# A change to a kernel

A Trainium2 kernel in raw Bass. Each change is traced through the code before it is run; then its result is given, and at the end why.

## The inputs

From the reference program:

~~~python
D_MODEL = 1024
BATCH = 1
SEQ = 256
DEPTH = 1
GRID_W = 64
CTX_LEN = 256
DA_HEADS = 4
DA_HEAD_DIM = 64
DA_V_DIM = 2 * DA_HEAD_DIM
DA_WIDTH = DA_HEADS * DA_V_DIM
HG_HEADS = 4
HG_HEAD_DIM = 128
HG_WIDTH = HG_HEADS * HG_HEAD_DIM
MIX_WIDTH = DA_WIDTH + HG_WIDTH
IN_WIDTH = 3 * DA_WIDTH + 5 * HG_WIDTH
SPLITS = (DA_WIDTH, 2 * DA_WIDTH, 3 * DA_WIDTH, 3 * DA_WIDTH + HG_WIDTH,
          3 * DA_WIDTH + 2 * HG_WIDTH, 3 * DA_WIDTH + 3 * HG_WIDTH, 3 * DA_WIDTH + 4 * HG_WIDTH)
CTX_KV_END = 3 * DA_WIDTH + 3 * HG_WIDTH
CTX_SPLITS = (DA_WIDTH, 2 * DA_WIDTH, 2 * DA_WIDTH + HG_WIDTH, 2 * DA_WIDTH + 2 * HG_WIDTH)
CHUNK = 64
Q_BLOCK = 128
N_EXPERTS = 16
CAPACITY_FACTOR = 2
EXPERT_FF = 1024
ROPE_THETA = 10000.0
NORM_EPS = 1e-6
DEPTH_2 = 2
N_MIXERS = 2
MLA_HEADS = 8
QK_NOPE = 128
QK_ROPE = 64
V_DIM = 128
Q_LORA = 256
KV_LORA = 128
MLA_WIDTH = MLA_HEADS * V_DIM
MLA_IN_WIDTH = Q_LORA + KV_LORA + QK_ROPE + MLA_WIDTH
ROPE_AXIS_DIM = QK_ROPE // 2
def setup_inputs(seed=0):
    out = dict(first_inputs(seed))
    for name, value in second_inputs(seed + 1).items():
        if name != "x":
            out[name + "_2"] = value
    return out
def setup_inputs(seed=0):
    import zlib
    import numpy as np
    out = dict(_drawn_inputs(seed))
    spreads = {}
    factors = {'norm_post_ffn': 3.835,
     'da_lambda_k2': 3.493,
     'ctx_2': 5.718,
     'norm_g_2': 8.0,
     'b_ada_2': 4.955,
     'mla_g_qa_2': 8.0,
     'mla_w_qup_2': 2.975,
     'mla_g_kva_2': 8.0,
     'final_g_2': 2.882}
    for name, (base, spread) in spreads.items():
        noise = np.random.default_rng([zlib.crc32(name.encode()), seed]).standard_normal(out[name].shape)
        drawn = base * np.exp(spread * noise) if base else spread * noise
        out[name] = jnp.asarray(drawn.astype(out[name].dtype))
    for name, factor in factors.items():
        out[name] = (out[name] * factor).astype(out[name].dtype)
    return out
~~~

## The kernel

This version passes the check below. Parts that the changes do not touch are left out, as marked.

~~~python
from contextlib import ExitStack
import numpy as np
import concourse.bass as bass
from concourse import mybir
ALU = mybir.AluOpType
ACT = mybir.ActivationFunctionType
F32 = mybir.dt.float32
U8 = mybir.dt.uint8
AX = mybir.AxisListType.X
P = 128
D = 1024
J = D // P
T = 256
TB = T // P
TN = 512
HEADS = 4
# ... lines 17 to 19 left out
LAMBDA_INIT = 0.8 - 0.6 * float(np.exp(0.0))
EPS = 1e-6
LEVELS = [64, 32, 16, 8, 4, 2, 1]
MH = 8
NOPE, ROPE, QL, KVL = 128, 64, 256, 128
# ... lines 25 to 28 left out
def f32_constants():
    s = np.arange(P)
    out, at = [], {}
    def put(name, a):
        a = np.asarray(a, np.float32).reshape(P, -1)
        at[name] = (sum(x.shape[1] for x in out), a.shape[1])
# ... lines 35 to 70 left out
    out.append(np.eye(P, dtype=bool))
    return np.concatenate(out, 1).astype(np.float32)
CONST, CONST_AT = f32_constants()
N_CONST = CONST.shape[1]
# ... lines 75 to 86 left out
class Steps:
    def __init__(self, eng, own, reached):
        self.eng, self.own, self.reached, self.last = eng, own, reached, None
    def did(self, ins, sem=None):
        s = sem or self.own
        self.reached[s.name] = self.reached.get(s.name, 0) + 1
        ins.then_inc(s, 1)
        self.last = (s, self.reached[s.name])
    def settle(self):
        self.eng.wait_ge(*self.last)
def block_program(nc, a, out):
    ctx = ExitStack()
    with ctx:
        sems = {}
        def sem(name):
            if name not in sems:
                sems[name] = ctx.enter_context(nc.semaphore(name))
            return sems[name]
        def sb(name, n, parts=P, dt=F32):
            return ctx.enter_context(nc.sbuf_tensor(name, [parts, n], dt))
# ... lines 107 to 113 left out
        small = sb("small", 256)
        xres = sb("xres", TB * D)
        hT = sb("hT", J * 2 * T)
        pair = sb("pair", 2 * TB * D)
        ctxb, tmpb = pair[:, 0:TB * D], pair[:, TB * D:]
        qT = sb("qT", HEADS * T)
        kT = sb("kT", HEADS * 2 * T)
        vda = sb("vda", 2 * TB * TN)
        gates = sb("gates", 2 * 1024 + 2 * 1040)
        qh = sb("qh", HEADS * T)
        ilat = sb("ilat", TB * TN)
        smat = sb("smat", HEADS * T)
# ... lines 126 to 130 left out
        junk = sb("junk", D, dt=mybir.dt.bfloat16)
# ... lines 132 to 159 left out
        def frees(steps, ins, name):
            b, n = turns[name]
            ins.then_inc(freed[b], 1)
            steps.last = (freed[b], n + 1)
# ... lines 164 to 167 left out
        def tile(name, src):
            stream.append((name, src))
        def mod_tile(i):
            l, o = divmod((i - 12) * TN, 3 * D)
# ... lines 172 to 175 left out
        for t in (3, None, 4, None, 6, None, 5, None, None, 1, None, None, 0, None, None, None, None, 2, None, 7):
            if t is None:
# ... lines 178 to 180 left out
        for n, i in enumerate(GATE_MODS):
            if n == 4:
                tile(("kvctx",), wtile(a["mla_w_in_2"][0], QL, KVL + ROPE))
# ... lines 184 to 214 left out
        def last_reader(name):
# ... lines 216 to 218 left out
            if kind == "in":
                return {3: ("zc", 0, TB - 1), 4: ("zc", 1, TB - 1), 6: ("hq", 1), 5: ("i", 2 * TB - 1),
                        1: ("k", HEADS - 1), 0: ("q", 1), 2: ("v", 2 * TB - 1), 7: ("g", TB - 1)}[name[1]]
            return {"out": ("y", TB - 1, name[-1]), "kvctx": ("kvc", TB - 1), "qup": ("qr", MH // 2 - 1),
                    "kvup": ("v2", 2 * TB - 1, 1), "mout": ("y2", TB - 1, name[-1]),
                    "fout": ("y3", TB - 1, name[-1]),
                    "min": {0: ("pa", TB - 1), 1: ("g2", 1), 2: ("g2", 3)}.get(name[-1]),
                    "fin": {0: ("fz", TB - 1, 0), 1: ("fz", TB - 1, 1), 2: ("fg", 1), 3: ("fg", 3)}.get(name[-1])}[kind]
# ... lines 227 to 242 left out
        xr3 = xres[:, :].rearrange("p (b d) -> p b d", b=TB)
        cx3 = ctxb[:, :].rearrange("p (b d) -> p b d", b=TB)
        tm3 = tmpb[:, :].rearrange("p (b d) -> p b d", b=TB)
        lfc = [ctxb[:, d * 1024:(d + 1) * 1024] for d in range(2)]
        kc = [tmpb[:, d * 1024:(d + 1) * 1024] for d in range(2)]
        gb, zb = xbuf[0], ebuf[1]
        q3 = qT[:, :].rearrange("p (h t) -> p h t", h=HEADS)
        k3 = kT[:, :].rearrange("p (h t) -> p h t", h=HEADS)
        v3 = vda[:, :].rearrange("p (b n) -> p b n", b=2 * TB)
        kg = [gates[:, d * 1024:(d + 1) * 1024] for d in range(2)]
        Bc = [gates[:, 2048 + d * 1040:2048 + (d + 1) * 1040].rearrange("p (h t) -> p h t", t=130) for d in range(2)]
        colof = lambda n: cols[:, ROWS[n][0]:ROWS[n][0] + ROWS[n][1]]
        act_cols = [act32[:, l * 256:(l + 1) * 256].rearrange("p (j m) -> p j m", j=J) for l in range(2)]
        ssq = small[:, 0:8]
        rr = small[:, 8:16]
        lbc = small[:, 16:24]
        omlb = small[:, 24:32]
        lamc = small[:, 32:33]
        dec = small[:, 40:48]
# ... lines 262 to 270 stand in the diff
        mc = modc[:, :].rearrange("p (s k j) -> p s k j", k=2, j=J)
        MIX, MIXC, FFN, MLA, MLAC, FNO = range(6)
        claim("rows", 0)
        claim("bias_rows", 1)
        for b in range(TB):
            for g in range(2):
                claim(("xT", 0, b, g), 2 + g)
        for i in FIRST_MODS:
            claim(("mod", i), i)
            claim(("modT", i), 4 + i)
        pb = [0]
        def pclaim(name):
            claim(name, pb[0] % 4)
            pb[0] += 1
        def claim_gate(d):
            for hp in range(2):
# ... lines 287 to 362 left out
        for b in range(TB):
            for h in range(HEADS):
# ... lines 365 to 367 left out
        for b in range(TB):
            if b:
                claim(("o", b), 7)
            for h in range(HEADS):
                n = b * HEADS + h
# ... lines 373 to 463 left out
        G = [hT[:, i * D:(i + 1) * D] for i in range(4)]
        post_norm = (state, state1)
        c2 = ctxb[:, :].rearrange("p (b d) -> p b d", b=TB)
# ... lines 467 to 529 left out
        def _(sp):
            sp.dma_start(rows, a["rows"]).then_inc(sem("rows_in"), 16)
            sp.dma_start(xr3, a["x"][0].rearrange("(b p) d -> p b d", p=P)).then_inc(sem("x_in"), 16)
            sp.dma_start(bias_rows, a["bias_rows"]).then_inc(sem("rows_in"), 16)
            for i, (name, src) in enumerate(stream):
# ... lines 535 to 537 left out
                sp.dma_start(slot_view(s, src.shape[1], src.shape[2]), src).then_inc(landed[s], 16)
# ... lines 539 to 546 left out
                sp.dma_start(slot_view(s, J, TN), expert_src(w, 0, n)).then_inc(landed[s], 16)
            with sp.Fori(1, E) as e:
                for s, (w, n) in enumerate(expert_tiles):
                    b = expert_bank[s]
                    sp.wait_ge(filled[b], e + exp_base[b])
                    sp.dma_start(slot_view(s, J, TN), expert_src(w, e, n)).then_inc(landed[s], 16)
            for i, (name, src) in enumerate(late):
                s = slot_of[name]
                if i < LATE_SLOTS:
                    sp.wait_ge(filled[expert_bank[s]], E + exp_base[expert_bank[s]])
                else:
                    wait_filled(sp, last_reader(late[i - LATE_SLOTS][0]))
                sp.dma_start(slot_view(s, src.shape[1], src.shape[2]), src).then_inc(landed[s], 16)
            for b in range(TB):
                sp.wait_ge(sem("result"), b + 1)
                sp.dma_start(out[0].rearrange("(b p) d -> p b d", p=P)[:, b, :], xr3[:, b, :])\
                  .then_inc(sem("stored"), 16)
# ... lines 564 to 570 stand in the diff
                pool.dma_start(lbrow[l][:, :], a["hg_lower_bound"].rearrange("l d n -> l (d n)")[l]
                               .partition_broadcast(P)).then_inc(sem("side_in"), 16)
            for i, n in enumerate(("da_lambda_q1", "da_lambda_k1", "da_lambda_q2", "da_lambda_k2")):
                pool.dma_start(lamrow[:, i * DH:(i + 1) * DH], a[n][0].partition_broadcast(P))\
                    .then_inc(sem("side_in"), 16)
# ... lines 576 to 592 stand in the diff
            with pool.Fori(0, E) as e:
                pool.wait_ge(filled[0], e + exp_base[0])
# ... lines 595 to 604 stand in the diff
                for i, (l, r) in enumerate(terms):
                    ins = pe.matmul(o, l, r, start=start and i == 0, stop=stop and i == len(terms) - 1)
                return ins
            def turn_chunks(name, src, g):
                o = pe_take(pe, name)
                for jj in range(4):
                    j = 4 * g + jj
                    ins = pe.transpose(o[:, jj * P:(jj + 1) * P], src[:, j * P:(j + 1) * P], ident)
                fills(ins, name)
            def mod_product(i):
                w = wait_tile(pe, ("ada", i))
                o = pe_take(pe, ("mod", i))
                for jj in range(2):
                    for q in range(4):
                        j = 2 * q + jj
                        ins = pe.matmul(o[32 * q:32 * q + 32, :], act_cols[i // 12][:, j, :], w[:, j, :],
                                        start=jj == 0, stop=jj == 1)
# ... lines 622 to 699 left out
            for d in range(2):
                pe.wait_ge(sem("kd_ready"), d + 1)
                o = pe_take(pe, ("S", d))
                for h in range(HEADS):
# ... lines 704 to 723 left out
            for h in range(HEADS):
# ... lines 725 to 747 left out
            for d in range(2):
                o = pe_take(pe, ("cross", d))
                q_ = (QF_, QB_)[d]
                for h in range(HEADS):
# ... lines 752 to 762 left out
            for b in range(TB):
                o = pe_take(pe, ("oh", b))
                for h in range(HEADS):
# ... lines 766 to 777 left out
            for s, (x, last) in enumerate(((q3, ("q",)), (k3, ("k",)))):
# ... lines 779 to 798 left out
            def context_product(kind, b=None, g=None):
                if kind == "c2T":
                    pe.wait_ge(sem("c2_normed"), b + 1)
                    turn_chunks(("c2T", b, g), c2[:, b, :], g)
                elif kind == "kvc":
                    w = wait_tile(pe, ("kvctx",), J, KVL + ROPE)
                    for g in range(2):
                        wait_copied(pe, ("c2T", b, g))
                    tokens_out(("kvc", b), w, uT, b, KVL + ROPE)
                else:
                    pe.wait_ge(sem("kvc_normed"), TB)
                    o = pe_take(pe, (kind,))
                    for b in range(TB):
                        src = kvn[:, b, 0:KVL] if kind == "kvcT" else kvn2[:, b, :]
                        ins = pe.transpose(o[:, b * P:(b + 1) * P], src, ident)
                    fills(ins, (kind,))
            da = [(b, h) for b in range(TB) for h in range(HEADS)]
# ... lines 816 to 819 left out
            for n, (b, h) in enumerate(da):
# ... lines 821 to 833 left out
                if h == HEADS - 1:
# ... lines 835 to 891 left out
            def expert(e, last):
# ... lines 893 to 921 left out
                for n in range(2):
                    for b in range(TB):
                        ins = pe.matmul(bank[4 + 2 * b + n][:, :], s_cur[:, b * P:(b + 1) * P], yb[n],
                                        start=False, stop=last)
                        if last:
                            fills(ins, ("f", b, n))
                if not last:
# ... lines 929 to 955 left out
            for b in range(TB):
                pe.transpose(o[:, b * P:(b + 1) * P], kvl[:, b, 0:KVL], ident)
# ... lines 958 to 963 left out
            wkv = wait_tile(pe, ("kvup",), 1, MH * (NOPE + KVL))
# ... lines 965 to 1051 left out
                fills(sum_of(o[:, :], [(z3[:, b, g * P:(g + 1) * P], fft[:, b * TN:(b + 1) * TN])
                                       for b in range(TB)]), ("fa", g))
                if g % 2:
                    m = g // 2
                    wait_copied(pe, ("fa", g - 1))
                    wait_copied(pe, ("fa", g))
                    o = pe_take(pe, ("fb", m))
                    for i in range(2):
                        x = faT[(g - 1 + i) % 4]
                        ins = sum_of(o[:, i * T:(i + 1) * T], [(fft[:, 2 * TN:2 * TN + P], x[:, 0:T]),
                                                               (fft[:, 2 * TN + P:2 * TN + 2 * P], x[:, T:2 * T])])
                    fills(ins, ("fb", m))
            for m in range(4):
                wait_copied(pe, ("fb", m))
            for b in range(TB):
                for n in range(2):
                    tokens_out(("y3", b, n), wait_tile(pe, ("fout", n)), oT3, b)
# ... lines 1069 to 1097 stand in the diff
                    o = wait_filled(act, name)
                    for j in range(4):
                        ins = act.activation(dst[:, j, t0 + b * P:t0 + (b + 1) * P], o[:, j * P:(j + 1) * P],
                                             ACT.Identity, bias=mc[:, s, 0, j:j + 1], scale=mc[:, s, 1, j:j + 1])
                        frees(st, ins, name) if j == 3 else st.did(ins)
            input_norm(0, xr3, "x_in")
            for b in range(TB):
                o = wait_filled(act, ("xT", 0, b, 0))
                frees(st, act.activation(hT3[:, 0:4, b * P:(b + 1) * P],
                                         o[:, :].rearrange("p (j t) -> p j t", j=4), ACT.Copy), ("xT", 0, b, 0))
            def take_mod(i):
                k = mod_turn[i]
                if k >= 2:
                    p = mod_seq[k - 2]
                    wait_filled(act, ("gt" if p in GATE_MODS else "modT", p))
                o = wait_filled(act, ("mod", i))
                frees(st, act.activation(modr_of(i), o[:, :], ACT.Copy), ("mod", i))
# ... lines 1115 to 1120 left out
            st.did(act.activation(lbt[:, 0:16], lbt[:, 0:16], ACT.Exp), sem("lb_exp"))
            act.wait_ge(sem("lbrow_shift"), 1)
            for l in range(2):
                st.did(act.activation(lbrow[l][:, :], lbrow[l][:, :], ACT.Exp), sem("lbrow_exp"))
            act.wait_ge(sem("lam_dot"), 1)
            st.did(act.activation(cf[:, 0:2], cf[:, 0:2], ACT.Exp), sem("lam_exp"))
            for d in range(2):
                for hp in range(2):
                    o = wait_filled(act, ("z", d, hp))
                    frees(st, act.activation(kg[d][:, hp * TN:(hp + 1) * TN], o[:, :], ACT.Exp, scale=-1.0),
                          ("z", d, hp))
                for b in range(TB):
                    o = wait_filled(act, ("zc", d, b))
                    frees(st, act.activation(kc[d][:, b * TN:(b + 1) * TN], o[:, :], ACT.Exp, scale=-1.0),
# ... lines 1135 to 1137 left out
                st.did(act.activation(ebuf[d], kg[d], ACT.Ln), sem("lf_ready"))
                act.wait_ge(sem("fc_ready"), d + 1)
                st.did(act.activation(lfc[d], kc[d], ACT.Ln), sem("lfc_ready"))
# ... lines 1141 to 1144 left out
            for d in range(2):
                for b in range(TB):
                    o = wait_filled(act, ("dsum", d, b))
                    frees(st, act.activation(kd[d][:, b * TN:(b + 1) * TN], o[:, :], ACT.Exp), ("dsum", d, b))
# ... lines 1149 to 1156 left out
            def decays(lo, hi):
                for k in range(lo, hi):
                    act.wait_ge(sem("distance"), k + 1)
                    st.did(act.activation(ebuf[k % 2], ebuf[k % 2], ACT.Exp), sem("decay"))
# ... lines 1161 to 1182 left out
            st.did(act.activation(QF_.rearrange("p (h t) -> p h t", t=P), Bc[0][:, :, 1:P + 1], ACT.Exp))
            kb3 = Bc[1].rearrange("p (h b) t -> p h b t", b=TB)
            kf3 = Bc[0].rearrange("p (h b) t -> p h b t", b=TB)
            st.did(act.activation(KFB[:, TN:2 * TN].rearrange("p (h t) -> p h t", t=P), kb3[:, :, 1, 0:P], ACT.Exp))
            st.did(act.activation(dec[:, 0:4], kf3[:, :, 0, P:P + 1].rearrange("p h t -> p (h t)"), ACT.Exp))
            st.did(act.activation(dec[:, 4:8], kb3[:, :, 1, P:P + 1].rearrange("p h t -> p (h t)"), ACT.Exp),
                   sem("end_decay"))
            act.wait_ge(sem("end_distance"), 1)
            st.did(act.activation(KFB[:, 0:TN], KFB[:, 0:TN], ACT.Exp))
            st.did(act.activation(QB_, QB_, ACT.Exp), sem("end_decay"))
            take_mod(COLUMN_MODS[10])
            for b in range(2 * TB):
                o = wait_filled(act, ("v", b))
                frees(st, act.activation(v3[:, b, :], o[:, :], ACT.Copy), ("v", b))
                if b == 1:
                    take_mod(COLUMN_MODS[11])
            for d in range(2):
                o = wait_filled(act, ("cross", d))
                frees(st, act.activation(XFB[:, d * TN:(d + 1) * TN], o[:, :], ACT.Copy), ("cross", d))
# ... lines 1202 to 1217 stand in the diff
                frees(st, act.activation(zb[:, b * TN:(b + 1) * TN], o[:, :], ACT.Copy), ("g", b))
            da = [(b, h) for b in range(TB) for h in range(HEADS)]
            def da_exp(n):
                b, h = da[n]
                if n >= 2:
                    wait_filled(act, ("aT",) + da[n - 2])
                for i in range(2):
                    act.wait_ge(sem("da_max"), 2 * n + i + 1)
                    o = bank[turns[("s", b, h, i)][0]]
                    c = (2 * n + i) % 4
                    frees(st, act.activation(pbuf[c], o[:, :], ACT.Exp, bias=mx[:, c:c + 1], scale=DH ** -0.5,
                                             accum_out=rs[:, c:c + 1]), ("s", b, h, i))
            def take_context(kind, b=None, g=None):
                if kind == "c2T":
                    o = wait_filled(act, ("c2T", b, g))
                    for jj in range(4):
                        j = 4 * g + jj
                        ins = act.activation(uT[:, j, b * P:(b + 1) * P], o[:, jj * P:(jj + 1) * P], ACT.Identity,
                                             bias=mc[:, MLAC, 0, j:j + 1], scale=mc[:, MLAC, 1, j:j + 1])
# ... lines 1237 to 1245 stand in the diff
                o = wait_filled(act, ("aT", b, h))
                frees(st, act.activation(aTb[n % 2], o[:, :], ACT.Copy), ("aT", b, h))
                if n + 2 < len(da):
# ... lines 1249 to 1258 stand in the diff
            for b in range(TB):
                for g in range(2):
                    o = wait_filled(act, ("mixT", b, g))
                    frees(st, act.activation(mixT[:, 4 * g:4 * g + 4, b * P:(b + 1) * P],
                                             o[:, :].rearrange("p (j t) -> p j t", j=4), ACT.Copy), ("mixT", b, g))
# ... lines 1264 to 1281 stand in the diff
            turned_modulated(("x1T",), h2T, FFN)
            for b in range(TB):
                act.wait_ge(sem("logit_max"), b + 1)
                frees(st, act.activation(aff[:, b, :], bank[turns[("logit", b)][0]][:, 0:E], ACT.Exp,
                                         bias=mx[:, b:b + 1], accum_out=rs[:, b:b + 1]), ("logit", b))
            for j in range(1, J, 2):
                o = wait_filled(act, ("xin", j))
                frees(st, act.activation(xin_all[:, j, :], o[:, :], ACT.Identity, bias=mc[:, FFN, 0, j:j + 1],
                                         scale=mc[:, FFN, 1, j:j + 1]), ("xin", j))
            for e in range(0, E, 2):
                o = wait_filled(act, ("ST", e))
                frees(st, act.activation(s_all[:, e * T:(e + 2) * T], o[:, :], ACT.Copy), ("ST", e))
            with act.Fori(0, E) as e:
                act.wait_ge(filled[0], e + (exp_base[0] + 1))
                act.activation(eg, bank[0][0:64, :], ACT.Exp, scale=-1.0).then_inc(sem("gate_exp"), 1)
                act.wait_ge(filled[1], e + (exp_base[1] + 1))
                act.activation(hmT, bank[1][:, :].rearrange("p (j n) -> p j n", j=4)[:, :, 0:64], ACT.Copy)\
                   .then_inc(freed[1], 1)
                act.wait_ge(filled[2], e + (exp_base[2] + 1))
                act.activation(yb[0], bank[2][:, :], ACT.Copy).then_inc(freed[2], 1)
            for b in range(TB):
                branch_norm("f", b)
            for b in range(TB):
                residual_norm(1, b)
# ... lines 1306 to 1316 stand in the diff
            for m in range(MH // 2):
                o = wait_filled(act, ("qn", m))
                frees(st, act.activation(ctxb[:, m * TN:(m + 1) * TN], o[:, :], ACT.Copy), ("qn", m))
            for m in range(MH // 2):
                o = wait_filled(act, ("qr", m))
                frees(st, act.activation(qraw[:, m * T:(m + 1) * T], o[:, 0:T], ACT.Copy), ("qr", m))
            for h in range(MH):
                o = wait_filled(act, ("kn", h))
                frees(st, act.activation(knT[:, h, :], o[:, :], ACT.Copy), ("kn", h))
            for b in range(2 * TB):
                for g in range(2):
                    o = wait_filled(act, ("v2", b, g))
                    if g == 0:
                        frees(st, act.activation(v2[:, b, 0:TN], o[:, :], ACT.Copy), ("v2", b, g))
            ml = [(h, b) for h in range(MH) for b in range(TB)]
            def mla_exp(n):
# ... lines 1333 to 1335 left out
                frees(st, act.activation(p2[n % 2], bank[turns[("s2",) + ml[n]][0]][:, :], ACT.Exp,
                                         bias=mx[:, n % 2:n % 2 + 1], scale=(NOPE + ROPE) ** -0.5,
                                         accum_out=rs[:, n % 2:n % 2 + 1]), ("s2",) + ml[n])
# ... lines 1339 to 1351 left out
                frees(st, act.activation(z3[:, b, 0:TN], o[:, :], ACT.Copy), ("fz", b, 0))
            for m in range(MH // 2):
                o = wait_filled(act, ("fg", m))
                st.did(act.activation(gates[:, m * TN:(m + 1) * TN], o[:, :], ACT.Exp, scale=-1.0), sem("fg_exp"))
            for g in range(8):
                o = wait_filled(act, ("fa", g))
                frees(st, act.activation(faT[g % 4], o[:, :], ACT.Copy), ("fa", g))
            for b in range(TB):
                residual_norm(3, b)
        @block.vector
        def _(dve):
            st = Steps(dve, sem("dve_step"), reached)
            def step(ins, signal=None):
                st.did(ins, sem(signal) if signal else None)
            def sigmoid_in_place(x, steps=2):
                step(dve.tensor_scalar(x, x, 1.0, None, ALU.add))
# ... lines 1368 to 1375 stand in the diff
            o = wait_filled(dve, "rows")
            frees(st, dve.tensor_copy(cols[:, :], o[:, 0:N_ROWS]), "rows")
            o = wait_filled(dve, "bias_rows")
            frees(st, dve.tensor_copy(biasc, o[:, 0:N_BIAS]), "bias_rows")
            st.settle()
            dve.wait_ge(sem("exp_c"), 1)
            sigmoid_in_place(ecol[:, 0:32])
            for l in range(2):
                for i in range(2):
                    c0 = (2 * l + i) * J
                    ins = dve.tensor_tensor(act_cols[l][:, :, i:i + 1].rearrange("p j m -> p (j m)"),
                                            cols[:, c0:c0 + J], ecol[:, c0:c0 + J], ALU.mult)
                    step(ins, "silu_c") if (l, i) == (1, 1) else step(ins)
            def input_norm(s):
                dve.wait_ge(sem("rstd_in"), s + 1)
                for b in range(TB):
                    c = 2 * s + b
                    step(dve.tensor_scalar((tm3, cx3)[s][:, b, :], (xr3, cx3)[s][:, b, :], rr[:, c:c + 1], None,
                                           ALU.mult), "normed")
            def turned_modulated(tag, dst, s, t0=0):
                for b in range(TB):
                    name = tag + (b, 1)
                    o = wait_filled(dve, name)
                    for j in range(4, 8):
                        ins = dve.tensor_scalar(dst[:, j, t0 + b * P:t0 + (b + 1) * P],
                                                o[:, (j - 4) * P:(j - 3) * P], mc[:, s, 1, j:j + 1],
                                                mc[:, s, 0, j:j + 1], ALU.mult, ALU.add)
# ... lines 1403 to 1409 left out
            def mod_columns(i):
# ... lines 1411 to 1414 left out
                for r, s in enumerate(sets):
                    c0 = (2 * s + k) * J + 4 * half
                    ins = dve.tensor_tensor(modc[:, c0:c0 + 4], v[:, :, r:r + 1].rearrange("p j r -> p (j r)"),
                                            biasc[:, 4 * i:4 * i + 4], ALU.add)
                    frees(st, ins, ("modT", i)) if r == len(sets) - 1 else step(ins)
            def fold(s, norm, signal):
                st.settle()
                step(dve.scalar_tensor_tensor(mc[:, s, 1, :], mc[:, s, 1, :], 1.0, norm, ALU.add, ALU.mult), signal)
# ... lines 1423 to 1429 left out
            for j in range(J):
                step(dve.tensor_scalar(hT3[:, j, 0:T], hT3[:, j, 0:T], mc[:, MIX, 1, j:j + 1], mc[:, MIX, 0, j:j + 1],
                                       ALU.mult, ALU.add), "hT_ready" if j == J - 1 else None)
# ... lines 1433 to 1450 left out
            for i in range(2):
                step(dve.tensor_reduce(cf[:, i:i + 1], lamrow[:, 2 * i * DH:(2 * i + 1) * DH], AX, ALU.add),
                     "lam_dot" if i else None)
            dve.wait_ge(sem("lb_exp"), 1)
            step(dve.tensor_tensor(lbt[:, 16:24], lbt[:, 0:8], lbt[:, 8:16], ALU.add))
# ... lines 1456 to 1460 left out
            step(dve.tensor_scalar(omlb, lbc, -1.0, 1.0, ALU.mult, ALU.add))
            dve.wait_ge(sem("lbrow_exp"), 2)
            step(dve.tensor_tensor(mrow, lbrow[0][:, :], lbrow[1][:, :], ALU.add))
# ... lines 1464 to 1468 left out
            step(dve.tensor_scalar(lbrow[1][:, :], lbrow[0][:, :], -1.0, 1.0, ALU.mult, ALU.add))
# ... lines 1470 to 1472 left out
            step(dve.tensor_scalar(lamc, cf[:, 2:3], -1.0, -LAMBDA_INIT, ALU.mult, ALU.add))
            step(dve.tensor_scalar(subln[:, :], subln[:, :], 1.0 - LAMBDA_INIT, None, ALU.mult))
            for d in range(2):
# ... lines 1476 to 1478 left out
                for h in range(HEADS):
                    c = 4 * d + h
                    step(dve.tensor_scalar(kg[d][:, h * T:(h + 1) * T], kg[d][:, h * T:(h + 1) * T],
                                           omlb[:, c:c + 1], lbc[:, c:c + 1], ALU.mult, ALU.add),
                         "f_ready" if h == HEADS - 1 else None)
# ... lines 1484 to 1489 left out
                for l in (1, 0):
                    r = lbrow[l][:, d * TN:(d + 1) * TN].rearrange("p (a n) -> p a n", a=1).broadcast_to([P, TB, TN])
                    step(dve.tensor_tensor(kc3, kc3, r, ALU.mult if l else ALU.add), None if l else "fc_ready")
                    st.settle()
                dve.wait_ge(sem("lf_ready"), d + 1)
                step(dve.tensor_scalar(kg[d], kg[d], -1.0, 1.0, ALU.mult, ALU.add))
                for hb in range(2 * HEADS):
                    step(dve.tensor_tensor_scan(Bc[d][:, hb, 1:P + 1], C("ones"), ebuf[d][:, hb * P:(hb + 1) * P],
                                                0.0, ALU.mult, ALU.add))
                dve.wait_ge(sem("lfc_ready"), d + 1)
                step(dve.tensor_scalar(kc[d], kc[d], -1.0, 1.0, ALU.mult, ALU.add))
# ... lines 1501 to 1508 left out
            def distance(k):
# ... lines 1510 to 1512 left out
                e = ebuf[k % 2].rearrange("p (h n x l) -> p h n x l", h=2 * HEADS, x=2, l=L)
                shift = Bc[d][:, :, 1 - d:P + 1 - d].rearrange("p h (n x l) -> p h n x l", x=2, l=L)
                mid = Bc[d][:, :, 0:P].rearrange("p h (n x l) -> p h n x l", x=2, l=L)[:, :, :, 1, 0:1]\
                    .broadcast_to([P, 2 * HEADS, nb, L])
# ... lines 1517 to 1562 left out
            step(dve.tensor_tensor(xbuf[n_lv % 3], kg[0], kg[1], ALU.add), "x_ready")
# ... lines 1564 to 1567 left out
            step(dve.tensor_tensor(KFB[:, 0:TN].rearrange("p (h t) -> p h t", t=P),
                                   kf3[:, :, 0, P:P + 1].broadcast_to([P, HEADS, P]), kf3[:, :, 0, 1:P + 1],
                                   ALU.subtract))
            step(dve.tensor_tensor(QB_.rearrange("p (h t) -> p h t", t=P),
                                   Bc[1][:, :, P:P + 1].broadcast_to([P, 2 * HEADS, P]), Bc[1][:, :, 0:P],
# ... lines 1573 to 1580 left out
            for d in range(2):
                wait_copied(dve, ("S", d))
                step(dve.tensor_tensor(state1[:, d * TN:(d + 1) * TN].rearrange("p (h t) -> p h t", t=P),
                                       state[:, d * TN:(d + 1) * TN].rearrange("p (h t) -> p h t", t=P),
                                       dec[:, 4 * d:4 * d + 4].rearrange("p (h t) -> p h t", t=1)
                                       .broadcast_to([P, HEADS, P]), ALU.mult), "state1_ready" if d else None)
            mod_columns(COLUMN_MODS[10])
            dve.wait_ge(sem("rstd_oh"), 1)
            for b in range(TB):
                o = wait_filled(dve, ("oh", b))
                for h in range(HEADS):
                    ins = dve.scalar_tensor_tensor(mix[:, b, TN + h * P:TN + (h + 1) * P], o[:, h * P:(h + 1) * P],
                                                   rr[:, 4 * b + h:4 * b + h + 1], hgn[:, :], ALU.mult, ALU.mult)
                    frees(st, ins, ("oh", b)) if h == HEADS - 1 else step(ins)
# ... lines 1595 to 1598 left out
            cosb = C("cos").rearrange("p (a t) -> p a t", a=1).broadcast_to([P, HEADS, T])
            sin2 = C("sin").rearrange("p (a t) -> p a t", a=1).broadcast_to([P, 2, T])
            for s, (x, tag) in enumerate(((q3, "q"), (k3, "k"))):
# ... lines 1602 to 1608 left out
                r3 = rtmp.rearrange("p (a t) -> p a t", a=HEADS)
                if s == 0:
                    for i in range(2):
                        ps = slice(64 * i, 64 * i + 64)
                        step(dve.tensor_tensor(qz[i][ps, :].rearrange("p (a t) -> p a t", a=HEADS),
                                               x[ps, :, 0:T], r3[ps], ALU.add))
                    st.settle()
                else:
                    step(dve.tensor_tensor(x[:, :, 0:T], x[:, :, 0:T], r3, ALU.add), "roped")
# ... lines 1618 to 1626 left out
            da = [(b, h) for b in range(TB) for h in range(HEADS)]
# ... lines 1628 to 1634 left out
            def gate_rows(n):
# ... lines 1636 to 1640 left out
                frees(st, dve.tensor_tensor(G[i][:, cs], o[:, :], G[i][:, cs], ALU.add), ("gt", GATE_MODS[n]))
# ... lines 1642 to 1644 left out
            def take_context(kind, b=None):
                if kind == "kvc":
                    dve.wait_ge(sem("rstd_kvc"), b + 1)
                    o = bank[turns[("kvc", b)][0]]
                    step(dve.tensor_scalar(kvn[:, b, :], o[:, 0:KVL], rr[:, b:b + 1], None, ALU.mult))
                    frees(st, dve.tensor_copy(kvn2[:, b, :].rearrange("p (a n) -> p a n", a=2),
                                              o[:, KVL:KVL + ROPE].rearrange("p (a n) -> p a n", a=1)
# ... lines 1652 to 1660 left out
            dve.wait_ge(sem("rstd_c2"), 1)
            for b in range(TB):
                step(dve.tensor_scalar(c2[:, b, :], c2[:, b, :], rr[:, b:b + 1], None, ALU.mult), "c2_normed")
            def da_difference(n):
# ... lines 1665 to 1674 left out
                step(dve.scalar_tensor_tensor(pbuf[c], pbuf[c], cf[:, c:c + 1], pbuf[c + 1], ALU.mult, ALU.add),
# ... lines 1676 to 1680 left out
            for n, (b, h) in enumerate(da):
# ... lines 1682 to 1691 left out
                if h == HEADS - 1:
                    dve.wait_ge(sem("rstd_o"), b + 1)
                    o = bank[turns[("o", b)][0]]
                    for i in range(HEADS):
                        ins = dve.scalar_tensor_tensor(mix[:, b, i * P:(i + 1) * P], o[:, i * P:(i + 1) * P],
                                                       rr[:, 4 * b + i:4 * b + i + 1], subln[:, :], ALU.mult, ALU.mult)
                        frees(st, ins, ("o", b)) if i == HEADS - 1 else step(ins)
# ... lines 1699 to 1704 left out
            def add_branch(tag, i, b, norm):
                if norm:
                    dve.wait_ge(sem("rstd_y"), norm)
                for n in range(2):
                    o = wait_filled(dve, (tag, b, n))
                    cs = slice(n * TN, (n + 1) * TN)
                    if norm:
                        ins = dve.scalar_tensor_tensor(xn[:, b, cs], o[:, :], rr[:, b:b + 1], G[i][:, cs],
# ... lines 1713 to 1717 left out
                step(dve.tensor_tensor(xr3[:, b, :], xr3[:, b, :], xn[:, b, :], ALU.add), "x_updated")
            def normalise(k, b, signal):
                dve.wait_ge(sem("rstd_x"), TB * k + b + 1)
                step(dve.tensor_scalar(xn[:, b, :], xr3[:, b, :], rr[:, 4 + b:5 + b], None, ALU.mult), signal)
# ... lines 1722 to 1740 left out
            for r in range(CAP // 8):
                src = affT if r == 0 else work
                step(dve.max(top8, src))
                st.settle()
                step(dve.match_replace(work, top8, src, -1.0))
# ... lines 1746 to 1748 left out
            step(dve.tensor_tensor_scan(work, affT, affT, 0.0, ALU.add, ALU.max))
# ... lines 1750 to 1760 left out
            for part in weighted_parts:
                e0, x = weighted_of(part)
                ne = x.shape[2]
# ... lines 1764 to 1769 left out
            for j in range(0, J, 2):
                o = wait_filled(dve, ("xin", j))
                frees(st, dve.tensor_scalar(xin_all[:, j, :], o[:, :], mc[:, FFN, 1, j:j + 1],
                                            mc[:, FFN, 0, j:j + 1], ALU.mult, ALU.add), ("xin", j))
            wait_filled(dve, ("ST", E - 2))
            step(dve.memset(vda[:, :], 0.0))
            hidden = sem("hidden_step")
            with dve.Fori(0, E) as e:
                dve.wait_ge(sem("gate_exp"), e + 1)
                dve.tensor_scalar(eg, eg, 1.0, None, ALU.add).then_inc(hidden, 1)
                dve.wait_ge(hidden, e * 3 + 1)
                dve.reciprocal(eg, eg).then_inc(hidden, 1)
                dve.wait_ge(hidden, e * 3 + 2)
                dve.tensor_tensor(eg, eg, bank[0][0:64, :], ALU.mult).then_inc(hidden, 1)
                dve.wait_ge(hidden, e * 3 + 3)
                dve.tensor_tensor(hm, eg, bank[0][64:P, :], ALU.mult).then_inc(freed[0], 1)
                dve.wait_ge(filled[3], e + (exp_base[3] + 1))
                dve.tensor_copy(yb[1], bank[3][:, :]).then_inc(freed[3], 1)
            for b in range(TB):
                add_branch("f", 1, b, TB + b + 1)
# ... lines 1790 to 1796 stand in the diff
                step(dve.tensor_scalar(kvl[:, b, :], o[:, QL:QL + KVL], rr[:, 2 + b:3 + b], None, ALU.mult))
                frees(st, dve.tensor_copy(kpl[:, b, :].rearrange("p (a n) -> p a n", a=2),
                                          o[:, QL + KVL:448].rearrange("p (a n) -> p a n", a=1)
                                          .broadcast_to([P, 2, ROPE])), ("pa", b))
            st.settle()
            step(dve.memset(cf[:, 8:9], 0.0), "lat_normed")
            o = wait_filled(dve, ("cqT",))
            for c in range(2):
                ins = dve.tensor_scalar(cqT[:, c, :], o[:, c * T:(c + 1) * T], colof("g_qa")[:, c:c + 1], None, ALU.mult)
                frees(st, ins, ("cqT",)) if c else step(ins)
            o = wait_filled(dve, ("ckT",))
            step(dve.tensor_scalar(ckv_all[:, 0:T], o[:, 0:T], colof("g_kva"), None, ALU.mult))
            frees(st, dve.tensor_copy(kp_all[:, 0:T], o[:, T:2 * T]), ("ckT",))
            st.settle()
            step(dve.memset(cf[:, 8:9], 0.0), "latT_ready")
            st.settle()
# ... lines 1813 to 1820 left out
            for m in range(MH // 2):
# ... lines 1822 to 1827 left out
                for i in range(2):
                    ps = slice(64 * i, 64 * i + 64)
                    step(dve.tensor_tensor(qrz[ps, 2 * m + i, :], q_[ps], t_[ps], ALU.add))
# ... lines 1831 to 1835 left out
            step(dve.tensor_tensor(kp_all[:, 0:T], kp_all[:, 0:T], rt[:, 0:T], ALU.add), "qk2_ready")
# ... lines 1837 to 1884 left out
            for b in range(TB):
                add_branch("y3", 3, b, 0)
                dve.wait_ge(sem("rstd_x"), TB * 3 + b + 1)
                step(dve.scalar_tensor_tensor(xr3[:, b, :], xr3[:, b, :], rr[:, 4 + b:5 + b], fgrow,
# ... lines 1889 to 1896 left out
def build(nc, arrays):
    a = {}
    for name, x in arrays.items():
        a[name] = nc.dram_tensor(name + "_dram", x.shape, mybir.dt.from_np(x.dtype), kind="ExternalInput").ap()
    out = nc.dram_tensor("out_dram", (1, T, D), F32, kind="ExternalOutput").ap()
# ... lines 1902 to 1916 left out
~~~

## The check

Each version is built for the chip and then run in the instruction-level simulator with its race detector on. The run must end, and the outputs must be finite and agree with the reference within bounds. A version can fail by a data race, a semaphore race, a deadlock, NaN or inf, wrong values, a read of memory that it has not written, or a refusal by the build. The simulator fills memory that was never written with NaN and refuses most reads of bytes that still belong to an earlier tile.

## Change 1, to the kernel above

~~~diff
--- before.py
+++ after.py
@@ -262,9 +262,7 @@
         mx = small[:, 48:56]
         rs = small[:, 56:64]
         cf = small[:, 64:80]
-        lnb = small[:, 80:88]
         ssum = small[:, 88:90]
-        epsc = small[:, 90:91]
         biasc = small[:, 152:152 + N_BIAS]
         ecol = small[:, 96:128]
         lbt = small[:, 128:152]
@@ -564,7 +562,14 @@
             sp.wait_ge(sem("stored"), 16 * TB)
         @block.gpsimd
         def _(pool):
+            roots = [0]
+            def root_inverse(c0, n, signal, src=ssq):
+                roots[0] += 1
+                pool.wait_ge(sem("mean_square"), roots[0])
+                pool.tensor_scalar(rr[:, c0:c0 + n], src[:, c0:c0 + n], EPS, -0.5, ALU.add, ALU.pow)\
+                    .then_inc(sem(signal), 1)
             pool.dma_start(const[:, :], a["const"]).then_inc(sem("const_in"), 16)
+            root_inverse(0, TB, "rstd_in")
             pool.wait_ge(landed[FIRST_MODS[-1]], 16)
             pool.dma_start(cx3, a["ctx"][0].rearrange("(b p) d -> p b d", p=P)).then_inc(sem("ctx_in"), 16)
             for l in range(2):
@@ -576,17 +581,27 @@
             pool.dma_start(subln[:, :], a["da_subln"][0].partition_broadcast(P)).then_inc(sem("side_in"), 16)
             pool.dma_start(hgn[:, :], a["hg_norm"][0].partition_broadcast(P)).then_inc(sem("side_in"), 16)
             pool.dma_start(scr[:, 5120:5120 + N_MASK], a["mask"]).then_inc(sem("mask_in"), 16)
+            root_inverse(TB, TB, "rstd_in")
             wait_filled(pool, ("oh", TB - 1))
             for i, n in enumerate(("norm_post_mix", "norm_post_ffn")):
                 pool.dma_start(post_norm[i][:, :], a[n][0].partition_broadcast(P)).then_inc(sem("post_in"), 16)
             pool.dma_start(c2, a["ctx_2"][0].rearrange("(b p) d -> p b d", p=P)).then_inc(sem("ctx2_in"), 16)
+            root_inverse(0, TB * HEADS, "rstd_oh")
+            root_inverse(0, TB, "rstd_c2")
             wait_filled(pool, ("g", TB - 1))
             for i, row in enumerate((a["b_ada"][0, 2 * D:3 * D], a["b_ada"][0, 5 * D:6 * D],
                                      a["b_ada_2"][0, 2 * D:3 * D], a["b_ada_2"][1, 2 * D:3 * D])):
                 pool.dma_start(G[i], row.partition_broadcast(P)).then_inc(sem("post_in"), 16)
+            root_inverse(0, HEADS, "rstd_o")
             wait_filled(pool, ("s", TB - 1, HEADS - 1, 1))
             pool.dma_start(router, a["w_router"][0].rearrange("(j p) e -> p j e", p=P)).then_inc(sem("router_in"), 16)
             pool.memset(zeros, 0.0).then_inc(sem("zeros_set"), 1)
+            for b in range(TB):
+                root_inverse(b, 1, "rstd_kvc")
+            root_inverse(HEADS, HEADS, "rstd_o")
+            for b in range(TB):
+                root_inverse(b, 1, "rstd_y", ssum)
+                root_inverse(4 + b, 1, "rstd_x")
             wait_copied(pool, ("xin", J - 1))
             wait_copied(pool, ("xin", J - 2))
             wait_copied(pool, ("ST", E - 2))
@@ -595,10 +610,18 @@
                 pool.tensor_copy(xin_cur, xin_all[:, :, bass.ds(e * CAP, CAP)]).then_inc(sem("tokens"), 1)
                 pool.wait_ge(sem("scattered"), e + 1)
                 pool.tensor_copy(s_cur, s_all[:, bass.ds(e * T, T)]).then_inc(sem("scatter_matrix"), 1)
+            for b in range(TB):
+                root_inverse(b, 1, "rstd_y", ssum)
+            for b in range(TB):
+                root_inverse(4 + b, 1, "rstd_x")
             pool.wait_ge(sem("x_updated"), 2 * TB)
+            root_inverse(0, 2 * TB, "rstd_lat")
             pool.dma_start(fft, a["fft"]).then_inc(sem("fft_in"), 16)
             wait_filled(pool, ("qr", MH // 2 - 1))
             pool.dma_start(fgrow, a["final_g_2"].partition_broadcast(P)).then_inc(sem("fg_in"), 16)
+            for k in range(2):
+                for b in range(TB):
+                    root_inverse(4 + b, 1, "rstd_x")
         @block.tensor
         def _(pe):
             def sum_of(o, terms, start=True, stop=True):
@@ -1069,29 +1092,18 @@
         @block.scalar
         def _(act):
             st = Steps(act, sem("act_step"), reached)
-            def root_inverse(c0, n, width, signal, pairs=False):
+            def square(src, c, width, last=False):
+                n = src.shape[1]
+                st.did(act.activation(junk[:, 0:n], src, ACT.Square, scale=float(width) ** -0.5,
+                                      accum_out=ssq[:, c:c + 1]), sem("mean_square") if last else None)
                 st.settle()
-                if pairs:
-                    for i in range(n):
-                        st.did(act.activation(ssq[:, c0 + i:c0 + i + 1], ssq[:, c0 + 2 * i:c0 + 2 * i + 1],
-                                              ACT.Identity, bias=ssq[:, c0 + 2 * i + 1:c0 + 2 * i + 2]))
-                        st.settle()
-                st.did(act.activation(lnb[:, c0:c0 + n], ssq[:, c0:c0 + n], ACT.Ln, bias=epsc, scale=1.0 / width))
-                st.settle()
-                st.did(act.activation(rr[:, c0:c0 + n], lnb[:, c0:c0 + n], ACT.Exp, scale=-0.5), sem(signal))
-            def square(src, c, n=None):
-                n = n or src.shape[1]
-                st.did(act.activation(junk[:, 0:n], src, ACT.Square, accum_out=ssq[:, c:c + 1]))
-                st.settle()
-            act.wait_ge(sem("eps_set"), 1)
             wait_copied(act, "rows")
             st.did(act.activation(ecol[:, 0:32], cols[:, 0:32], ACT.Exp, scale=-1.0), sem("exp_c"))
             st.settle()
             def input_norm(s, x, name):
                 act.wait_ge(sem(name), 16)
                 for b in range(TB):
-                    square(x[:, b, :], 2 * s + b)
-                root_inverse(2 * s, 2, D, "rstd_in")
+                    square(x[:, b, :], 2 * s + b, D, b == TB - 1)
             def turned_modulated(tag, dst, s, t0=0, tail=()):
                 for b in range(TB):
                     name = tag + (b, 0)
@@ -1202,16 +1214,13 @@
             for b in range(TB):
                 o = wait_filled(act, ("oh", b))
                 for h in range(HEADS):
-                    square(o[:, h * P:(h + 1) * P], 4 * b + h)
-            root_inverse(0, 8, P, "rstd_oh")
-            st.settle()
+                    square(o[:, h * P:(h + 1) * P], 4 * b + h, P, (b, h) == (TB - 1, HEADS - 1))
+            act.wait_ge(sem("rstd_oh"), 1)
             act.wait_ge(sem("ctx2_in"), 16)
             for b in range(TB):
                 wait_copied(act, ("oh", b))
             for b in range(TB):
-                square(c2[:, b, :], b)
-            root_inverse(0, 2, D, "rstd_c2")
-            st.settle()
+                square(c2[:, b, :], b, D, b == TB - 1)
             for b in range(TB):
                 o = wait_filled(act, ("g", b))
                 st.did(act.activation(gb[:, b * TN:(b + 1) * TN], o[:, :], ACT.Exp, scale=-1.0), sem("gb_exp"))
@@ -1237,9 +1246,7 @@
                         frees(st, ins, ("c2T", b, g)) if jj == 3 else st.did(ins)
                 elif kind == "kvc":
                     o = wait_filled(act, ("kvc", b))
-                    square(o[:, 0:KVL], b)
-                    root_inverse(b, 1, KVL, "rstd_kvc")
-                    st.settle()
+                    square(o[:, 0:KVL], b, KVL, True)
             da_exp(0)
             da_exp(1)
             for n, (b, h) in enumerate(da):
@@ -1249,10 +1256,10 @@
                     da_exp(n + 2)
                 if h == HEADS - 1:
                     o = wait_filled(act, ("o", b))
+                    if b == 0:
+                        act.wait_ge(sem("rstd_c2"), 1)
                     for i in range(HEADS):
-                        square(o[:, i * P:(i + 1) * P], 4 * b + i)
-                    root_inverse(4 * b, 4, P, "rstd_o")
-                    st.settle()
+                        square(o[:, i * P:(i + 1) * P], 4 * b + i, P, i == HEADS - 1)
                 for name in context_work[n]:
                     take_context(*name)
                 take_mod(GATE_MODS[n])
@@ -1264,18 +1271,12 @@
             def branch_norm(tag, b):
                 for n in range(2):
                     o = wait_filled(act, (tag, b, n))
-                    square(o[:, :], 2 * b + n)
+                    square(o[:, :], 2 * b + n, D)
                 st.did(act.activation(ssum[:, b:b + 1], ssq[:, 2 * b:2 * b + 1], ACT.Identity,
-                                      bias=ssq[:, 2 * b + 1:2 * b + 2]))
-                st.settle()
-                st.did(act.activation(lnb[:, b:b + 1], ssum[:, b:b + 1], ACT.Ln, bias=epsc, scale=1.0 / D))
-                st.settle()
-                st.did(act.activation(rr[:, b:b + 1], lnb[:, b:b + 1], ACT.Exp, scale=-0.5), sem("rstd_y"))
+                                      bias=ssq[:, 2 * b + 1:2 * b + 2]), sem("mean_square"))
             def residual_norm(k, b):
                 act.wait_ge(sem("x_updated"), TB * k + b + 1)
-                square(xr3[:, b, :], 4 + b)
-                root_inverse(4 + b, 1, D, "rstd_x")
-                st.settle()
+                square(xr3[:, b, :], 4 + b, D, True)
             for b in range(TB):
                 branch_norm("y", b)
                 residual_norm(0, b)
@@ -1306,11 +1307,8 @@
             turned_modulated(("x2T",), u2T, MLA)
             for b in range(TB):
                 o = wait_filled(act, ("pa", b))
-                square(o[:, 0:QL], b)
-                square(o[:, QL:QL + KVL], 2 + b)
-            root_inverse(0, 2, QL, "rstd_lat")
-            root_inverse(2, 2, KVL, "rstd_lat")
-            st.settle()
+                square(o[:, 0:QL], b, QL)
+                square(o[:, QL:QL + KVL], 2 + b, KVL, b == TB - 1)
             for m in range(MH // 2):
                 o = wait_filled(act, ("g2", m))
                 st.did(act.activation(tmpb[:, m * TN:(m + 1) * TN], o[:, :], ACT.Exp, scale=-1.0), sem("g2_exp"))
@@ -1368,8 +1366,6 @@
                 st.settle()
                 step(dve.reciprocal(x, x))
                 st.settle()
-            st_eps = dve.memset(epsc, EPS)
-            step(st_eps, "eps_set")
             step(dve.memset(act32[:, :], 0.0))
             for d in range(2):
                 step(dve.memset(Bc[d][:, :, 0:1], 0.0))
@@ -1790,7 +1786,7 @@
             for b in range(TB):
                 normalise(1, b, "x2_normed")
             turned_modulated(("x2T",), u2T, MLA)
-            dve.wait_ge(sem("rstd_lat"), 2)
+            dve.wait_ge(sem("rstd_lat"), 1)
             for b in range(TB):
                 o = bank[turns[("pa", b)][0]]
                 step(dve.tensor_scalar(cqn[:, b, :], o[:, 0:QL], rr[:, b:b + 1], None, ALU.mult))
~~~

### Trace

**Step 1, the hunks.**
- Aliases `lnb` and `epsc` in `small` are dropped.
- Pool gains `root_inverse`: it waits on `mean_square` at `roots[0]`, then writes `rr[:, c0:c0+n]` from `ssq` or `ssum` with add and pow. Calls are placed among its DMAs and around its `Fori`.
- ScalarE loses `root_inverse`. `square` gains a width and `last`, which selects `mean_square`. The `eps_set` wait goes.
- The oh part gains `wait_ge(sem("rstd_oh"), 1)`. The c2, kvc, o, branch, residual and lat parts lose their Ln/Exp pairs. The o part gains a `rstd_c2` wait at b == 0.
- VectorE loses the eps memset, and its `rstd_lat` wait drops from 2 to 1.

**Step 2, arithmetic.** `square` applies `scale=width ** -0.5` before Square, so the accumulator holds sum(x²)/width. For D the scale is 1/32. Pool computes (ms + 1e-6)^-0.5, the value of the old Exp(-0.5·Ln(ms + eps)). In `branch_norm` both halves use D, and `ssum` adds them to a mean over 1024. For lat, columns 0 and 1 use 256 and columns 2 and 3 use 128, so one call with n = 4 covers both widths. Values agree.

**Step 3, operand rules.** `rr`, `ssq` and `ssum` are fp32 in SBUF, so GpSimd touches no PSUM. Each is a few columns wide at 4-byte alignment. The Trainium skill does not say whether pow is available on GpSimd. Nothing printed forbids it.

**Step 4, does the count of roots match the count of signals?** ScalarE order:
- x is 1, ctx is 2, oh is 3, c2 is 4
- o(0) is 5, kvc(0) is 6, kvc(1) is 7, o(1) is 8
- y0, x0, y1, x1 are 9 to 12
- f0, f1 are 13 and 14; residual 1 is 15 and 16
- lat is 17; residuals 2 and 3 are 18 to 21

Pool order: `rstd_in` twice, oh, c2, o, kvc twice, o, then (y,x) twice is 12, y twice is 14, x twice is 16, lat 17, four x is 21. The numbers match if both kvc items fall between o(0) and o(1). `context_work` is left out, so that placement is not visible. At n = 3 the o squares precede the context items, which permits it.

**Step 5, can different increments meet a `mean_square` wait?** Every increment comes from ScalarE, whose queue is strict FIFO. Earlier squares in a group are settled before the signalling one, since each `square` ends in `st.settle()`. The `ssum` activation comes after both squares settled. Reaching k therefore covers all inputs of root k.

**Step 6, reuse of `ssq` while pool reads it.**
- Root 1 reads 0:2 and root 2 reads 2:4. The oh squares write 0:8, but oh depends on the normalised inputs, which VectorE makes after `rstd_in`.
- The c2 squares write 0:2 after root 3 reads 0:8. The added `act.wait_ge(sem("rstd_oh"), 1)` orders them.
- The o(0) squares write 0:4 after root 4 reads 0:2. The added `rstd_c2` wait covers it.
- kvc(0) writes column 0 after root 5 reads 0:4. No direct wait stands between. VectorE waits `rstd_o` at h == 3 before it frees ("o",0), and ("o",1) is claimed on bank 7. PE must take that bank before accumulating for b = 1. If kvc(0) is produced after that take, its fill carries the order. The exact PE lines are left out, so this is a suspicion neither shown nor refuted.
- o(1) writes 4:8, last read by root 3. y(0) writes 0 and 1, last read by the kvc roots; the y product depends on context and mix work behind them.
- residual(0) writes column 4 after root 8. o(1) went through VectorE after `rstd_o`, then mixT and y, so it is ordered.

**Step 7, reuse of `rr`.** Root k now starts after ScalarE's k-th signal, which stands after the waits that preceded ScalarE's old write. Root 4 overwrites 0:2 only after `wait_copied(act, ("oh", b))`, so VectorE has finished with the oh factors. Root 17 writes 0:4 after pool's `x_updated` ≥ 4, so the f factors are consumed. Columns 4 and 5 are signalled after x updates.

**Step 8, can pool's blocking order form a cycle?**
- Root 1 precedes the ctx DMA. It needs only `x_in`, rows copied and the squares.
- Root 2 follows `ctx_in` and the side DMAs, all issued already.
- `wait_filled(("oh",1))` precedes the `c2` DMA. ScalarE waits `rstd_oh` before `ctx2_in`, and pool issues the DMA before root 3. No cycle.
- `wait_filled(("g",1))` follows root 4. ScalarE reads g after c2, and the G DMAs follow it. No cycle.
- Roots 6 and 7 stand behind `wait_filled(("s",1,3,1))`, the score of n = 7. VectorE waits `rstd_kvc` in its context work. Would PE fill that score without VectorE passing the wait? ScalarE runs `da_exp(n + 2)`, so exp(5) is at n = 3, and two pairs of score buffers (`c = (2n+i) % 4`) suggest score 7 needs only that release. If kvc(0) is at n = 4, PE can reach its n = 5 scores unless transposes of n = 5 come first and need VectorE. Lines inside the PE and VectorE loops are left out, so the hang cannot be established.
- Roots 9 to 12 precede the xin waits, and xin comes after x1. Roots 13 onward follow the `Fori`, as do their signals.

**Step 9, removed waits and names.** `branch_norm` loses the settle after the `ssum` sum. The next squares write other columns, and ScalarE is FIFO. `eps_set` has no printed reader left. `rstd_lat` reaches 1 once, matching VectorE. `rstd_y` reaches 4 and `rstd_x` 8, matching `TB + b + 1` and `TB * 3 + b + 1`.

**Step 10, weighing.** No printed line yields a certain fault. The riskiest places are pool's score wait ahead of the kvc roots, and kvc(0)'s write to `ssq` column 0 behind root 5. For the latter, the closing line would be VectorE's `rstd_o` wait. The two added ScalarE waits sit where no other chain exists. A pass is the forecast, with a hang the main alternative.

Verdict before the run: it passes the check (chance of passing: 68 in 100).

### Result

The version was refused by the build.

~~~text
AssertionError: tensor_scalar on nc.gpsimd: op0=add and op1=pow must each be one of bypass, add, subtract, mult, max, min, is_equal, is_gt, is_ge, is_le, is_lt, the Pool engine's TENSOR_SCALAR op set (neuron-cc: NCC_IXCG966 "Instruction engine check failed (Pool)"; a bit-vector op pair is a Vector-engine-only form there, NCC_IBIR766). not_equal and the bit-vector ops run on nc.vector.tensor_scalar; divide, pow, mod and abs_max on neither engine's tensor_scalar
  line 1898, in build: block_program(nc, a, out)
  line 563, in block_program: @block.gpsimd
  line 572, in _: root_inverse(0, TB, "rstd_in")
  line 569, in root_inverse: pool.tensor_scalar(rr[:, c0:c0 + n], src[:, c0:c0 + n], EPS, -0.5, ALU.add, ALU.pow)\
~~~

## Trying a fix

The message refuses `pool.tensor_scalar` with `op0=add and op1=pow`: `pow` is outside the Pool engine's listed set, and it adds that neither engine's `tensor_scalar` has it. The change's `root_inverse` set this off; its first call, for `rstd_in`, stops the build, and all 21 roots share that line, so no other printed place repeats it. Step 3 doubted the operation but passed it. A repair can form (ms + EPS)^-0.5 on Pool from listed operations, keeping the Ln/Exp pairs off ScalarE. Comparisons with powers of 16 give a guess between a quarter of the root and the root; eight Newton steps y(1.5 - 0.5xy²) finish it. Freed columns 80:88 hold the temporary. The kvc roots also move ahead of Pool's score wait, the likely hang of step 8.

~~~diff
--- before.py
+++ after.py
@@ -263,4 +263,5 @@
         rs = small[:, 56:64]
         cf = small[:, 64:80]
+        root_tmp = small[:, 80:88]
         ssum = small[:, 88:90]
         biasc = small[:, 152:152 + N_BIAS]
@@ -563,10 +564,28 @@
         @block.gpsimd
         def _(pool):
-            roots = [0]
+            roots, rooted = [0, 0], {}
+            def root_step(ins):
+                roots[1] += 1
+                ins.then_inc(sem("root_step"), 1)
+                pool.wait_ge(sem("root_step"), roots[1])
             def root_inverse(c0, n, signal, src=ssq):
                 roots[0] += 1
                 pool.wait_ge(sem("mean_square"), roots[0])
-                pool.tensor_scalar(rr[:, c0:c0 + n], src[:, c0:c0 + n], EPS, -0.5, ALU.add, ALU.pow)\
-                    .then_inc(sem(signal), 1)
+                x, y, t = src[:, c0:c0 + n], rr[:, c0:c0 + n], root_tmp[:, 0:n]
+                root_step(pool.tensor_scalar(x, x, EPS, 1.0, ALU.add, ALU.mult))
+                root_step(pool.tensor_scalar(y, x, 0.0, 4.0 ** -7, ALU.mult, ALU.add))
+                for k in range(-4, 7):
+                    root_step(pool.tensor_scalar(t, x, 16.0 ** k, 0.75 * 4.0 ** -k, ALU.is_lt, ALU.mult))
+                    root_step(pool.tensor_tensor(y, y, t, ALU.add))
+                for k in range(8):
+                    root_step(pool.tensor_tensor(t, y, y, ALU.mult))
+                    root_step(pool.tensor_tensor(t, t, x, ALU.mult))
+                    root_step(pool.tensor_scalar(t, t, -0.5, 1.5, ALU.mult, ALU.add))
+                    ins = pool.tensor_tensor(y, y, t, ALU.mult)
+                    if k < 7:
+                        root_step(ins)
+                ins.then_inc(sem(signal), 1)
+                rooted[signal] = rooted.get(signal, 0) + 1
+                pool.wait_ge(sem(signal), rooted[signal])
             pool.dma_start(const[:, :], a["const"]).then_inc(sem("const_in"), 16)
             root_inverse(0, TB, "rstd_in")
@@ -594,9 +613,9 @@
                 pool.dma_start(G[i], row.partition_broadcast(P)).then_inc(sem("post_in"), 16)
             root_inverse(0, HEADS, "rstd_o")
+            for b in range(TB):
+                root_inverse(b, 1, "rstd_kvc")
             wait_filled(pool, ("s", TB - 1, HEADS - 1, 1))
             pool.dma_start(router, a["w_router"][0].rearrange("(j p) e -> p j e", p=P)).then_inc(sem("router_in"), 16)
             pool.memset(zeros, 0.0).then_inc(sem("zeros_set"), 1)
-            for b in range(TB):
-                root_inverse(b, 1, "rstd_kvc")
             root_inverse(HEADS, HEADS, "rstd_o")
             for b in range(TB):
~~~

Every Pool operation is now add, mult or is_lt, and each dependent step waits on the one before, the last one on its own signal. Mean squares from EPS up to about 8e8 converge. EPS is added in place, so `ssq` and `ssum` need the same ordering before reuse as the old read did. Unproven are that ordering at kvc(0), column 0, and the left-out placement of the kvc items behind the count of signals. A pass is somewhat likelier than not. Chance of passing: 62 in 100.

The patched version passed the check.

The pass confirms the repair: it cures the refusal for the check and keeps the roots on Pool; it was not run on a chip. The hang of step 8 was a suspicion that the step could not establish, so "likely" overstated it. Moving the kvc roots rested on left-out lines and was not tested alone; the router DMA and the `zeros` memset now wait behind them. "Every Pool operation is now add, mult or is_lt" holds only inside `root_inverse`. Above 16^7 the guess exceeds the root, and near 8e8 eight steps are too few.

## Why change 1 failed

The build decides this case: both ops of a Pool `tensor_scalar` must be in the set that the message lists. The check comes before any run, so no wait or value of this version was tested. Before the change these roots were formed on ScalarE by `ACT.Ln` and then `ACT.Exp` with `scale=-0.5`, so the rule never applied to them.

On a chip. The build refuses this version, so no program exists and nothing reaches a chip.

On a chip. The build refuses this version, so no program exists and nothing reaches a chip.

The trace in hindsight. The forecast was wrong, and step 3 is where it failed. It asked about the right operator and closed with "Nothing printed forbids it", so the absence of a printed rule served as permission. Step 10 then left pow out of its risks, and its "No printed line yields a certain fault" is false, because the printed `ALU.add, ALU.pow` line is the one that the build refuses. It also said that the two added ScalarE waits "sit where no other chain exists", which is false at least for `rstd_oh`: VectorE waits for `rstd_oh` before it frees the ("oh", b) banks, and ScalarE runs `wait_copied(act, ("oh", b))` for both b before the c2 squares.

The printed code gave a warning. In the printed lines before the change no `ALU.pow` appears, and Pool's printed compute was a `memset` and two `tensor_copy` calls. A first `tensor_scalar` on that engine, with an operator new to the printed code, deserved the largest doubt. The exact list stands in the message.

The root count of step 4 (21) recounts correctly. The suspicion of step 6, root 5 against kvc(0), raised no race in the patched version, where Pool also writes `ssq` and no added wait holds ScalarE behind root 5. As to the suspicion of step 8, the patched version moved the kvc roots ahead of the score wait, so its pass does not show whether the old order would hang.

To carry over. When a change moves arithmetic to an engine's `tensor_scalar` with an ALU operator that the printed code never used there, check each of op0 and op1 against that engine's op set. If no list is at hand, count it as an open risk of refusal.
